# A change to a kernel

A Trainium2 kernel in raw Bass. Each change is traced through the code before it is run; then its result is given, and at the end why.

## The inputs

From the reference program:

~~~python
D_MODEL = 1024
BATCH = 1
SEQ = 256
DEPTH = 2
DEC_BATCH = 8
DEC_SEQ = 8
PAST_LEN = 2048
PAGE_SIZE = 128
D_MIX = D_MODEL
D_A = D_MIX // 2
N_A = 64
H_A = D_A // N_A
D_B = D_MIX - D_A
H_B = 4
DK_B = D_B // H_B
R_W = 64
R_A = 64
R_G = 128
RWKV_COLS = 3 * D_A + R_W + R_A + R_G
MLSTM_COLS = 4 * D_B + 2 * H_B
IN_COLS = RWKV_COLS + MLSTM_COLS
RWKV_SPLITS = [D_A, 2 * D_A, 3 * D_A, 3 * D_A + R_W, 3 * D_A + R_W + R_A]
MLSTM_SPLITS = [2 * D_B, 3 * D_B, 4 * D_B, 4 * D_B + H_B]
CONV_W = 4
CHUNK = 64
D_FF = 2816
ALPHA = (2.0 * DEPTH) ** 0.25
BETA = (8.0 * DEPTH) ** -0.25
LN_EPS = 1e-5
GN_EPS = 64e-5
MH_EPS = 1e-6
kernel_name = 'hymba_rwkv7_mlstm_macaron_deepnorm_step'
~~~

The reference program's inputs, by name, type and shape:

~~~text
x_prompt: float32 [1, 256, 1024]
x_sample: float32 [8, 8, 1024]
state_shift: float32 [2, 8, 1792]
state_wkv: float32 [2, 8, 8, 64, 64]
state_conv: float32 [2, 8, 3, 1024]
state_C: float32 [2, 8, 4, 128, 128]
state_n: float32 [2, 8, 4, 128]
state_m: float32 [2, 8, 4]
ffn1_wg: float32 [2, 1024, 2816]
ffn1_wu: float32 [2, 1024, 2816]
ffn1_wd: float32 [2, 2816, 1024]
ln1_g: float32 [2, 1024]
ln1_b: float32 [2, 1024]
w_in: float32 [2, 1024, 3848]
mu_shift: float32 [2, 1792]
w0: float32 [2, 512]
w2: float32 [2, 64, 512]
a0: float32 [2, 512]
a2: float32 [2, 64, 512]
g2: float32 [2, 128, 512]
k_k: float32 [2, 512]
k_a: float32 [2, 512]
r_k: float32 [2, 8, 64]
gn_g: float32 [2, 512]
gn_b: float32 [2, 512]
conv_w: float32 [2, 4, 1024]
conv_b: float32 [2, 1024]
i_bias: float32 [2, 4]
f_bias: float32 [2, 4]
mh_g: float32 [2, 512]
w_out: float32 [2, 1024, 1024]
ln2_g: float32 [2, 1024]
ln2_b: float32 [2, 1024]
ffn2_wg: float32 [2, 1024, 2816]
ffn2_wu: float32 [2, 1024, 2816]
ffn2_wd: float32 [2, 2816, 1024]
ln3_g: float32 [2, 1024]
ln3_b: float32 [2, 1024]
~~~

## The kernel

This version passes the check below. Parts that the changes do not touch are left out, as marked.

~~~python
import math
from contextlib import ExitStack
import concourse.bass as bass
from concourse import mybir
ALU = mybir.AluOpType
ACT = mybir.ActivationFunctionType
F32 = mybir.dt.float32
F32R = mybir.dt.float32r
AX_X = mybir.AxisListType.X
P = 128
NEG = -1e30
E_HALF = math.exp(-0.5)
class Signal:
    def __init__(self, sem, n, head=0):
        self.sem, self.n, self.head = sem, n, head
    def by(self, L, k):
        return L * self.n + (self.head + k)
def hymba_kernel(nc, I, O):
    DEPTH, DM, FF = I["ffn1_wg"].shape
# ... lines 20 to 22 left out
    T = TP + TS
    HA, NA = I["state_wkv"].shape[2:4]
    HB, DK = I["state_C"].shape[2:4]
    CW = I["conv_w"].shape[1]
    DA, DB = HA * NA, HB * DK
# ... lines 28 to 32 left out
    KT = DM // P
    NFF = FF // P
    CH = 64
    NPC = TP // CH
    NCH = NPC + 1
    NJ = DA // P
    NRW = 3 * NJ + 2
    NQK = 2 * DB // P
    NIN = NQK + 2 * HB + NRW
    RCOLS = I["mu_shift"].shape[1]
    GCOL = RCOLS + 4 * DB
    LEAD = CW - 1
    SEG = LEAD + ST
    S0C = LEAD + TP
    W = S0C + SB * SEG
# ... lines 48 to 50 left out
    RS = 4
    NUP, NDN = 2 * NFF, NFF // 2
    FFN = NUP + 2 * NDN
    U1 = 0
    WI = U1 + FFN
    WO = WI + NIN
    U2 = WO + KT
    NPOS = U2 + FFN
    LOOK = 3
# ... lines 60 to 66 left out
    with ExitStack() as ctx:
        def sb(name, shape, dt=F32):
            return ctx.enter_context(nc.sbuf_tensor(name, shape, dt))
        def signal(name, n, head=0):
            return Signal(ctx.enter_context(nc.semaphore(name)), n, head)
        raw = sb("raw", [P, RS, KT * P])
        with ExitStack() as rings:
# ... lines 74 to 80 stand in the diff
        spare = sb("spare", [P, 2 * KT * T])
        z = sb("z", [P, KT, T])
        ident = sb("ident", [P, P])
        ones = sb("ones", [P, P])
        means = sb("means", [P, P])
        headones = sb("headones", [P, P])
# ... lines 87 to 101 left out
        V_CW = V_CB + NQK
        NV1 = V_CW + CW * NQK
        V_LN = NV1
        NV2 = 6 * KT
        vec = sb("vec", [P, NV1 + NV2])
# ... lines 107 to 113 stand in the diff
            n = math.prod(dims)
            assert at + n <= of.shape[1], (at, dims)
            v = of[0:rows, at:at + n]
            if len(dims) == 1:
                return v
            names = " ".join(f"d{i}" for i in range(len(dims)))
            return v.rearrange(f"p ({names}) -> p {names}", **{f"d{i}": d for i, d in enumerate(dims)})
        FB = 16000 + RCOLS + 2 * DB
        silu = area(FB, 2, T)
# ... lines 123 to 128 stand in the diff
        hist_shift = area(16000, P, rows=SB * NRW)
        hist_conv = area(16000 + P, 2, P, rows=HALF)
        xrows = area(OPEN, NTT, DM)
# ... lines 132 to 178 left out
        slot = lambda c: (c + 1) % NCH
# ... lines 180 to 209 left out
        PART = [slice(q * CH, (q + 1) * CH) for q in range(2)]
        bank = [ctx.enter_context(nc.psum_tensor(f"bank{i}", [P, 512], F32)) for i in range(8)]
        raw_in = [signal(f"raw_in{s}", 0) for s in range(RS)]
        hi_ready = signal("hi_ready", NPOS)
        lo_ready = signal("lo_ready", NPOS)
        used = signal("used", NPOS)
# ... lines 216 to 222 left out
        x_ready = signal("x_ready", 3 * KT)
        silu_ready = signal("silu_ready", 2 * NFF)
        up_done = signal("up_done", 2 * NFF, 2)
        hl_done = signal("hl_done", 2 * NFF, 2)
        z_ready = signal("z_ready", 3 * KT)
        sq_ready = signal("sq_ready", 3 * KT)
        group_ready = signal("group_ready", 3)
        stats_ready = signal("stats_ready", 3)
        msq_ready = signal("msq_ready", 3)
# ... lines 232 to 237 stand in the diff
        vec_turned = signal("vec_turned", 1)
        vec_ready = signal("vec_ready", 1)
        hist_in = signal("hist_in", 48)
# ... lines 241 to 254 left out
        m_out = signal("m_out", 32)
# ... lines 256 to 296 left out
        n_out = signal("n_out", 48)
# ... lines 298 to 328 left out
        wkv_left = signal("wkv_left", 32)
# ... lines 330 to 357 left out
        def bcast(ap, dim, n):
            sh = list(ap.shape)
            sh[dim] = n
            return ap.broadcast_to(sh)
# ... lines 362 to 369 left out
        def heads4(b, at=0):
# ... lines 371 to 1524 left out
        def memory_term(pool, L, j):
            own = bcast(bmask[:, :].rearrange("p (b o) -> p b o", o=1), 2, NA)
            for q in range(2):
                src = bcast(bkt[NPC][:, j, q:q + 1, :], 1, SB)
                last = pool.tensor_tensor(bktm[j][q], src, own, ALU.mult)
            last.then_inc(memory_terms.sem, 1)
        def pool_mixers(pool, L):
# ... lines 1532 to 1595 left out
            dma(lay(O["p_n"]).rearrange("l b h d -> (l b h) d"), nrow[0:HB, :]).then_inc(n_out.sem, 16)
            dma(lay(O["s_n"]).rearrange("l b h d -> (l b h) d"), nrow[HB:HB + SB * HB, :]).then_inc(n_out.sem, 16)
            pool.wait_ge(sw_ready.sem, sw_ready.by(L, NJ + 1))
            carry(pool)
            dma(lay(O["p_wkv"]).rearrange("l b (j q) v k -> (q v) (l b j) k", q=2), pwkv_out[:, :, :]).then_inc(
                wkv_left.sem, 16)
            dma(lay(O["s_wkv"]).rearrange("l b (j q) v k -> (q v) (l b j) k", q=2),
                wkv_out[:, :, :, :].rearrange("p b j k -> p (b j) k")).then_inc(wkv_left.sem, 16)
        def slot_of(L, p):
            return (L * NPOS + p) % RS
        def each(eng, first, count, body):
            turns = count // RS
            if turns > 1:
                with eng.Fori(0, turns) as i:
                    for u in range(RS):
                        body(first + u, i)
            else:
                for u in range(RS * turns):
                    body(first + u, 0)
            for u in range(RS * turns, count):
                body(first + u, 0)
# ... lines 1617 to 1622 stand in the diff
                   I["x_sample"].rearrange("b t d -> (b t) d")]
            for n, (_, rows) in enumerate(TT):
                sp.dma_start(xrows[0:rows, n, :], tok[n]).then_inc(rows_in[n].sem, 16)
            for L in range(DEPTH):
                def load(p, i, src):
                    slot = slot_of(L, p)
                    dst = raw[:, slot, :].rearrange("p (k n) -> p k n", n=src.shape[-1])
                    if L or p >= RS:
                        sp.wait_ge(lo_ready.sem, lo_ready.by(L, RS * i + p - RS + 1))
                    sp.dma_start(dst, src).then_inc(raw_in[slot].sem, 16)
                def columns(w, col, n=P):
                    return w[bass.ds(L, 1), :, bass.ds(col, n)].rearrange("l (k p) n -> p (l k) n", p=P)
                def ffn(base, wg, wu, wd):
                    def up(p, i):
                        d = p - base
                        src = columns(wg if d % 2 == 0 else wu, (i * (RS // 2) + d // 2) * P)
                        load(p, i, src)
# ... lines 1640 to 1642 left out
                    for half in range(2):
                        first = base + NUP + half * NDN
                        def down(p, i):
                            src = wd[bass.ds(L, 1), bass.ds((i * RS + (p - first)) * 2 * P, 2 * P),
# ... lines 1647 to 1681 left out
        def three_passes(pe, out, slot, at, hi, lo, start, stop):
            w_hi, w_lo = whi[:, slot, at:at + P], wlo[:, slot, at:at + P]
            pe.matmul(out, w_hi, hi, start=start, stop=False)
            pe.matmul(out, w_hi, lo, start=False, stop=False)
            return pe.matmul(out, w_lo, hi, start=False, stop=stop)
        @block.tensor
        def _(pe):
            pe.wait_ge(ident_ready.sem, 1)
            for n, (at, rows) in enumerate(TT):
                pe.wait_ge(rows_in[n].sem, 16)
                for k in range(KT):
                    mm = pe.transpose(bank[k][:, at:at + rows], xrows[0:rows, n, k * P:(k + 1) * P],
# ... lines 1694 to 1696 left out
            for L in range(DEPTH):
# ... lines 1698 to 1702 left out
                def early_chunk(p, out):
# ... lines 1704 to 1708 left out
                    last.then_inc(used.sem, 1)
                def first_chunks(base, which, outs):
                    for n in range(LOOK):
                        pe.wait_ge(lo_ready.sem, lo_ready.by(L, base + n + 1))
                    before = KT * (which - 1)
                    for k in range(KT + 1):
                        if k < KT:
                            pe.wait_ge(xh_ready.sem, xh_ready.by(L, before + k + 1))
                            for n in range(LOOK):
                                slot = slot_of(L, base + n)
                                for w in (whi, wlo):
                                    pe.matmul(outs[n], w[:, slot, k * P:(k + 1) * P], xh[:, k, :],
                                              start=(k == 0 and w is whi), stop=False)
                        if k:
                            pe.wait_ge(x_ready.sem, x_ready.by(L, before + k))
                            for n in range(LOOK):
                                last = pe.matmul(outs[n], whi[:, slot_of(L, base + n), (k - 1) * P:k * P],
# ... lines 1726 to 1731 stand in the diff
                    order = [*range(NJ, KT), *range(NJ)]
                    for n in range(LOOK):
                        pe.wait_ge(lo_ready.sem, lo_ready.by(L, WO + n + 1))
                    for k in order:
                        if k < NJ:
                            pe.wait_ge(ya_split.sem, ya_split.by(L, k + 1))
                        for n in range(LOOK):
                            last = three_passes(pe, bank[WO_BANKS[n]][:, 0:T], slot_of(L, WO + n), k * P, xh[:, k, :],
                                                xl[:, k, :], k == order[0], k == order[-1])
                            if k == order[-1]:
                                last.then_inc(used.sem, 1)
                def ln_sums_of_group(which):
                    pe.wait_ge(group_ready.sem, group_ready.by(L, which + 1))
                    for out, src in zip(LN_SUMS[which], (zsum, sqsum)):
                        pe.matmul(out[:, 0:T], means[:, :], src, start=True, stop=False)
                def ln_sums(which):
                    sums = LN_SUMS[which]
                    for o in range(GROUP[which], KT):
                        pe.wait_ge(z_ready.sem, z_ready.by(L, which * KT + o + 1))
                        pe.matmul(sums[0][:, 0:T], means[:, :], z[:, o, :], start=False, stop=(o == KT - 1))
                        pe.wait_ge(sq_ready.sem, sq_ready.by(L, which * KT + o + 1))
                        mm = pe.matmul(sums[1][:, 0:T], means[:, :], sq[:, o, :], start=False, stop=(o == KT - 1))
                    mm.then_inc(stats_ready.sem, 1)
                def ffn(base, f, which):
                    def up(p, i):
                        d = p - base
# ... lines 1758 to 1783 stand in the diff
                                pe.wait_ge(hl_done.sem, hl_done.by(L, f * NFF + 2 * RS * i + 2 * (p - first) + 2))
                            for k2 in range(2):
                                k = 2 * RS * i + 2 * (p - first) + k2
                                for o in range(4):
                                    hid = lambda t: (t[:, k, :] if isinstance(i, int) else
                                                     t[:, bass.ds(k, 1), :].rearrange("p k t -> p (k t)"))
                                    last = three_passes(
                                        pe, banks[o], slot_of(L, p), (4 * k2 + o) * P, hid(hh), hid(hl),
                                        p == first and k2 == 0, p == first + NDN - 1 and k2 == 1)
                            last.then_inc(used.sem, 1)
                        down(first, 0)
# ... lines 1795 to 1804 stand in the diff
                for i in range(2):
                    last = turn(pe, bank[7][:, i * HALF:(i + 1) * HALF], hist_conv[:, i, :])
                last.then_inc(hist_turned.sem, 1)
# ... lines 1808 to 1834 left out
                for p in range(WO + LOOK, WO + KT):
                    if p == WO + 3:
                        pe.wait_ge(sw_ready.sem, sw_ready.by(L, NJ + 1))
# ... lines 1838 to 1845 stand in the diff
                for half in range(2):
                    for k in range(4):
                        last = pe.transpose(bank[2 * n + half][0:rows, k * P:(k + 1) * P],
                                            x[:, 4 * half + k, at:at + rows], ident[:, :])
                    last.then_inc(end_turned.sem, 1)
        @block.scalar
        def _(act):
            act.wait_ge(ident_ready.sem, 1)
            act.activation(early, ident[0:1, 0:1], ACT.Copy)
            for L in range(DEPTH):
                def split_hi(p, i=0):
                    slot = slot_of(L, p)
                    act.wait_ge(raw_in[slot].sem, 16 * (i + (L * NPOS + p) // RS + 1))
                    if L or p >= RS:
                        act.wait_ge(used.sem, used.by(L, RS * i + p - RS + 1))
                    act.activation(whi[:, slot, :], raw[:, slot, :], ACT.Copy).then_inc(hi_ready.sem, 1)
                def squares(first, last, which):
# ... lines 1863 to 1876 stand in the diff
                        act.wait_ge(norm_ready.sem, norm_ready.by(L, which * KT + o + 1))
                        if not last_norm:
                            act.activation(xh[:, o, :], z[:, o, :], ACT.Identity,
                                           bias=vec[:, g0 + KT + o:g0 + KT + o + 1]).then_inc(xh_ready.sem, 1)
                    for o in range(KT):
                        act.activation(x[:, o, :], z[:, o, :], ACT.Identity,
                                       bias=vec[:, g0 + KT + o:g0 + KT + o + 1]).then_inc(xf_ready.sem, 1)
                def ffn(base, f, which, follow):
                    def up(p, i):
                        split_hi(p + LOOK, i)
                        d = p - base
                        if d % 2:
                            pair = (RS // 2) * i + d // 2
                            act.wait_ge(used.sem, used.by(L, RS * i + p))
# ... lines 1891 to 1909 stand in the diff
                        act.activation(xh[:, k, :], x[:, k, :], ACT.Copy).then_inc(x0_hi.sem, 1)
                        if k in (3, 6):
                            split_hi(k // 3 - 1)
                    split_hi(2)
# ... lines 1914 to 1943 left out
                        second_exponents(act, L)
                    if t == 24:
                        copy_gate_columns(act, L)
# ... lines 1947 to 1958 stand in the diff
                act.activation(xrows[0:rows, n, 4 * P:8 * P], bank[2 * n + 1][0:rows, :], ACT.Copy).then_inc(
                    end_high.sem, 1)
        @block.vector
        def _(dve):
            dve.nop().then_inc(up_done.sem, 2)
            dve.nop().then_inc(hl_done.sem, 2)
# ... lines 1965 to 1967 left out
            for L in range(DEPTH):
                def split_lo(p, i=0):
                    slot = slot_of(L, p)
                    dve.wait_ge(hi_ready.sem, hi_ready.by(L, RS * i + p + 1))
                    dve.tensor_tensor(wlo[:, slot, :], raw[:, slot, :], whi[:, slot, :].bitcast(F32),
                                      ALU.subtract).then_inc(lo_ready.sem, 1)
                def residual(first, last, which, c, b0, done):
                    dve.wait_ge(xf_ready.sem, xf_ready.by(L, which * KT))
                    for o in range(first, last):
                        dve.wait_ge(used.sem, used.by(L, done(o)))
# ... lines 1978 to 1991 stand in the diff
                        dve.tensor_tensor(z[:, o:o + 2, :], z[:, o:o + 2, :],
                                          bcast(mean.rearrange("p (k t) -> p k t", k=1), 1, 2), ALU.subtract)
                    dve.drain()
                    dve.wait_ge(rstd_ready.sem, rstd_ready.by(L, which + 1))
                    g0 = V_LN + which * 2 * KT
                    last_norm = L == DEPTH - 1 and which == 2
                    def low(o):
                        dve.wait_ge(xh_ready.sem, xh_ready.by(L, which * KT + o + 1))
                        dve.scalar_tensor_tensor(out=xl[:, o, :], in0=z[:, o, :],
                                                 scalar=vec[:, g0 + KT + o:g0 + KT + o + 1],
                                                 in1=xh[:, o, :].bitcast(F32), op0=ALU.add,
                                                 op1=ALU.subtract).then_inc(x_ready.sem, 1)
                    for o in range(KT):
                        dve.scalar_tensor_tensor(out=z[:, o, :], in0=z[:, o, :], scalar=vec[:, g0 + o:g0 + o + 1],
                                                 in1=rstd, op0=ALU.mult, op1=ALU.mult).then_inc(norm_ready.sem, 1)
                        if o + 6 < KT:
                            dve.tensor_tensor(z[:, o + 6, :], z[:, o + 6, :], mean, ALU.subtract)
                        dve.drain()
                        if o and not last_norm:
                            low(o - 1)
                    if not last_norm:
                        low(KT - 1)
                def ffn(base, f, which, follow):
                    def up(p, i):
                        split_lo(p + LOOK, i)
                        d = p - base
                        if d % 2:
                            s = (d // 2) % 2
                            pair = f * NFF + (RS // 2) * i + d // 2
# ... lines 2021 to 2047 stand in the diff
                ffn(U1, 0, 0, range(WI, WI + LOOK))
                presets(dve, L)
                for t in range(NIN):
                    if t + LOOK < NIN:
                        split_lo(WI + t + LOOK)
# ... lines 2053 to 2083 left out
                vector_mixers(dve, L, split_lo)
                def mixed(p):
                    residual(p, p + 1, 1, 1.0 / ALPHA, WO_BANKS[p % 4], lambda o: WO + o + 1)
                split_lo(WO + LOOK)
                for p in range(LOOK):
# ... lines 2089 to 2098 stand in the diff
                dve.tensor_copy(xrows[0:rows, n, 0:4 * P], bank[2 * n][0:rows, :]).then_inc(end_low.sem, 1)
        @block.gpsimd
        def _(pool):
            make_identity(pool)
            for k in range(KT):
                pool.wait_ge(x0_hi.sem, k + 1)
                pool.tensor_tensor(xl[:, k, :], x[:, k, :], xh[:, k, :].bitcast(F32), ALU.subtract).then_inc(
                    x0_low.sem, 1)
            for L in range(DEPTH):
                start_layer(pool, L)
# ... lines 2109 to 2115 stand in the diff
                    with pool.Fori(0, NFF // 2) as i:
                        one(0, i)
                        one(1, i)
                def group_sums(which):
                    for o in range(1, GROUP[which]):
# ... lines 2121 to 2125 left out
                    last.then_inc(group_ready.sem, 1)
# ... lines 2127 to 2131 left out
                pool.wait_ge(xf_ready.sem, xf_ready.by(L, KT))
# ... lines 2133 to 2144 left out
def kernel(**inputs):
# ... lines 2146 to 2154 left out
    for name, like in _OUTS:
# ... lines 2156 to 2158 left out
        outs[name] = nc.dram_tensor(f"out_{name}", shape, F32, kind="ExternalOutput").ap()
# ... lines 2160 to 2162 left out
~~~

## The check

Each version is built for the chip and then run in the instruction-level simulator with its race detector on. The run must end, and the outputs must be finite and agree with the reference within bounds. A version can fail by a data race, a semaphore race, a deadlock, NaN or inf, wrong values, a read of memory that it has not written, or a refusal by the build. The simulator fills memory that was never written with NaN and refuses most reads of bytes that still belong to an earlier tile.

## Change 1, to the kernel above

~~~diff
--- before.py
+++ after.py
@@ -74,7 +74,10 @@
             whi = rings.enter_context(nc.sbuf_tensor("whi", [P, RS, KT * P], F32R))
             wlo = rings.enter_context(nc.sbuf_tensor("wlo", [P, RS, KT * P], F32R))
         ring = sb("ring", [P, 2 * RS * KT * P])
-        x = sb("x", [P, KT, T])
+        with ExitStack() as unscaled:
+            rhi = unscaled.enter_context(nc.sbuf_tensor("rhi", [P, KT, T + 2], F32R))
+        xwide = sb("x", [P, KT, T + 2])
+        x = xwide[:, :, 0:T]
         with ExitStack() as split:
             xh = split.enter_context(nc.sbuf_tensor("xh", [P, KT, T], F32R))
             xl = split.enter_context(nc.sbuf_tensor("xl", [P, KT, T], F32R))
@@ -107,7 +110,9 @@
         with ExitStack() as hidden:
             hh = hidden.enter_context(nc.sbuf_tensor("hh", [P, NFF, T], F32R))
             hl = hidden.enter_context(nc.sbuf_tensor("hl", [P, NFF, T], F32R))
-        SCW = 27840
+            between = hidden.enter_context(nc.sbuf_tensor("between", [P, 24256 - 2 * NFF * T], F32))
+            rlo = hidden.enter_context(nc.sbuf_tensor("rlo", [P, KT, T + 2], F32R))
+        SCW = 27824
         scratch = sb("scratch", [P, SCW])
         OPEN = 2 * NFF * T
         def area(at, *dims, rows=P, of=scratch):
@@ -123,6 +128,8 @@
         hval = area(FB + 2 * T, 2, T)
         sq = area(FB + 4 * T, KT, T)
         mean, var, rstd, zsum, sqsum = (area(FB + (4 + KT + i) * T, T) for i in range(5))
+        assert FB + (9 + KT) * T <= 24256
+        scaled_g, scaled_u, root = (area(16384 + i * (T + 2), T + 2) for i in range(3))
         vrow1 = area(OPEN, P)
         vrow2 = area(OPEN + P, P)
         HALF = SB * LEAD * NQK // 2
@@ -232,6 +239,10 @@
         var_ready = signal("var_ready", 3)
         rstd_ready = signal("rstd_ready", 3)
         norm_ready = signal("norm_ready", 3 * KT)
+        gb_hi = signal("gb_hi", 0)
+        gb_lo = signal("gb_lo", 0)
+        scaled_ready = signal("scaled_ready", 0)
+        hh_ready = signal("hh_ready", 0)
         xh_ready = signal("xh_ready", 3 * KT)
         xf_ready = signal("xf_ready", 3 * KT)
         vrows_in = signal("vrows_in", 16 * 17)
@@ -1617,6 +1628,16 @@
         LN_SUMS = [(bank[4], bank[5]), (bank[0], bank[1]), (bank[4], bank[5])]
         WO_BANKS = (5, 7, 6, 4)
         GROUP = (4, KT - 1, 4)
+        RAW = {(0, 1): 0, (1, 0): 1, (1, 1): 2}
+        RAW_BANKS = (5, 7, 6)
+        RAW_SUMS = (bank[4], bank[0])
+        def bank_of(L, f, d):
+            return bank[RAW_BANKS[d]] if (L, f) in RAW and d < LOOK else bank[d % RS]
+        def sums_of(L, which):
+            return RAW_SUMS if which == 1 or (which == 2 and L + 1 < DEPTH) else LN_SUMS[which]
+        def gain_and_bias(which):
+            g0 = V_LN + which * 2 * KT
+            return vec[:, g0:g0 + 2 * KT].rearrange("p (s k) -> p k s", s=2)
         @block.sync
         def _(sp):
             tok = [I["x_prompt"][0, 0:P, :], I["x_prompt"][0, P:2 * P, :],
@@ -1726,6 +1747,46 @@
                                                  xl[:, k - 1, :], start=False, stop=(k == KT))
                                 if k == KT:
                                     last.then_inc(used.sem, 1)
+                def raw_chunks(base, f):
+                    which = 2 * f - 1
+                    before = KT * which
+                    for n in range(LOOK):
+                        pe.wait_ge(lo_ready.sem, lo_ready.by(L, base + n + 1))
+                    pe.wait_ge(z_ready.sem, z_ready.by(L, before + (KT - 1 if f else 4)))
+                    pe.wait_ge(gb_hi.sem, RAW[L, f] + 1)
+                    pe.wait_ge(gb_lo.sem, RAW[L, f] + 1)
+                    for k in range(KT + 1):
+                        if k == 4:
+                            pe.wait_ge(z_ready.sem, z_ready.by(L, before + KT))
+                            pe.wait_ge(group_ready.sem, group_ready.by(L, which + 1))
+                            for out, src in zip(RAW_SUMS, (zsum, sqsum)):
+                                pe.matmul(out[:, 0:T], means[:, :], src, start=True, stop=False)
+                            for o in range(GROUP[which], KT):
+                                pe.matmul(RAW_SUMS[0][:, 0:T], means[:, :], z[:, o, :], start=False, stop=(o == KT - 1))
+                                pe.wait_ge(sq_ready.sem, sq_ready.by(L, before + o + 1))
+                                mm = pe.matmul(RAW_SUMS[1][:, 0:T], means[:, :], sq[:, o, :], start=False,
+                                               stop=(o == KT - 1))
+                            mm.then_inc(stats_ready.sem, 1)
+                        if k < KT:
+                            pe.wait_ge(xh_ready.sem, xh_ready.by(L, before + k + 1))
+                            for n in range(LOOK):
+                                slot = slot_of(L, base + n)
+                                for w in (whi, wlo):
+                                    pe.matmul(bank_of(L, f, n)[:, 0:T + 2], w[:, slot, k * P:(k + 1) * P], rhi[:, k, :],
+                                              start=(k == 0 and w is whi), stop=False)
+                        if k:
+                            pe.wait_ge(x_ready.sem, x_ready.by(L, before + k))
+                            for n in range(LOOK):
+                                last = pe.matmul(bank_of(L, f, n)[:, 0:T + 2],
+                                                 whi[:, slot_of(L, base + n), (k - 1) * P:k * P],
+                                                 rlo[:, k - 1, :], start=False, stop=(k == KT))
+                                if k == KT:
+                                    last.then_inc(used.sem, 1)
+                def chunk_of_raw(p, i, out):
+                    pe.wait_ge(lo_ready.sem, lo_ready.by(L, RS * i + p + 1))
+                    for k in range(KT):
+                        last = three_passes(pe, out, slot_of(L, p), k * P, rhi[:, k, :], rlo[:, k, :], k == 0, k == KT - 1)
+                    last.then_inc(used.sem, 1)
                 def first_mixes():
                     pe.wait_ge(sw_ready.sem, sw_ready.by(L, NJ))
                     pe.wait_ge(yb_split.sem, yb_split.by(L, 1))
@@ -1758,26 +1819,39 @@
                         if d % 2 == 0:
                             pe.wait_ge(up_done.sem, up_done.by(L, f * NFF + (RS // 2) * i + d // 2 - 1))
                         chunk_of_columns(p, i, bank[d % RS][:, 0:T])
+                    def up_raw(p, i):
+                        d = p - base
+                        if d % 2 == 0:
+                            pe.wait_ge(up_done.sem, up_done.by(L, f * NFF + (RS // 2) * i + d // 2 - 1))
+                        chunk_of_raw(p, i, bank[d % RS][:, 0:T + 2])
                     pe.wait_ge(up_done.sem, up_done.by(L, f * NFF))
-                    if L == 0 and f == 0:
+                    if (L, f) in RAW:
+                        raw_chunks(base, f)
+                        for d in range(LOOK, 2 * RS):
+                            if d == RS:
+                                pe.wait_ge(var_ready.sem, var_ready.by(L, 2 * f))
+                            if d == 2 * RS - 1:
+                                pe.wait_ge(up_done.sem, up_done.by(L, f * NFF + 2))
+                            chunk_of_raw(base + d, 0, bank[d % RS][:, 0:T + 2])
+                        each(pe, base + 2 * RS, NUP - 2 * RS, up_raw)
+                    else:
                         early_chunk(base, bank[0][:, 0:T])
-                        for p in range(base + 1, base + LOOK):
+                        for p in range(base + 1, base + RS):
                             up(p, 0)
-                    else:
-                        first_chunks(base, 2 * f, [bank[n][:, 0:T] for n in range(LOOK)])
-                    up(base + LOOK, 0)
-                    each(pe, base + RS, NUP - RS, up)
+                        each(pe, base + RS, NUP - RS, up)
                     if f == 0:
                         pe.wait_ge(vrows_in.sem, vrows_in.by(L, 16 * 17))
-                        pe.transpose(bank[7][:, 0:NV1], vrow1[0:NV1, :], ident[0:NV1, 0:NV1])
-                        pe.transpose(bank[7][:, NV1:NV1 + NV2], vrow2[0:NV2, :],
+                        pe.wait_ge(up_done.sem, up_done.by(L, NFF - 1))
+                        pe.transpose(bank[0][:, 0:NV1], vrow1[0:NV1, :], ident[0:NV1, 0:NV1])
+                        pe.transpose(bank[0][:, NV1:NV1 + NV2], vrow2[0:NV2, :],
                                      ident[0:NV2, 0:NV2]).then_inc(vec_turned.sem, 1)
-                        pe.wait_ge(vec_ready.sem, vec_ready.by(L, 1))
                     for half in range(2):
                         first = base + NUP + half * NDN
                         banks = [bank[4 * (1 - half) + o][:, 0:T] for o in range(4)]
                         if half:
                             pe.wait_ge(up_done.sem, up_done.by(L, (f + 1) * NFF))
+                            if f == 0:
+                                pe.wait_ge(vec_ready.sem, vec_ready.by(L, 1))
                         def down(p, i, c=None):
                             pe.wait_ge(lo_ready.sem, lo_ready.by(L, RS * i + p + 1))
                             if half == 0:
@@ -1795,10 +1869,12 @@
                         each(pe, first + 1, 2 * RS, down)
                         if half:
                             pe.wait_ge(consts.sem, 1)
-                            ln_sums_of_group(which)
+                            if (L, which) != (0, 2):
+                                ln_sums_of_group(which)
                         down(first + 2 * RS + 1, 0)
                         down(first + 2 * RS + 2, 0)
-                    ln_sums(which)
+                    if (L, which) != (0, 2):
+                        ln_sums(which)
                 ffn(U1, 0, 0)
                 pe.wait_ge(hist_in.sem, hist_in.by(L, 48))
                 turn(pe, bank[6][:, 0:SB * NRW], hist_shift[:, :])
@@ -1838,8 +1914,6 @@
                     if p - WO >= 4:
                         pe.wait_ge(z_ready.sem, z_ready.by(L, KT + p - WO - 3))
                     chunk_of_columns(p, 0, bank[WO_BANKS[(p - WO) % 4]][:, 0:T])
-                ln_sums_of_group(1)
-                ln_sums(1)
                 ffn(U2, 1, 2)
             pe.wait_ge(xf_ready.sem, DEPTH * 3 * KT)
             for n, (at, rows) in enumerate(TT):
@@ -1863,14 +1937,24 @@
                     for o in range(first, last):
                         act.wait_ge(z_ready.sem, z_ready.by(L, which * KT + o + 1))
                         act.activation(sq[:, o, :], z[:, o, :], ACT.Square).then_inc(sq_ready.sem, 1)
-                def layer_norm(which):
+                def gain_and_bias_hi(which):
+                    act.activation(rhi[:, :, T:T + 2], gain_and_bias(which), ACT.Copy).then_inc(gb_hi.sem, 1)
+                def raw_hi(first, last, which):
+                    g0 = V_LN + which * 2 * KT
+                    for o in range(first, last):
+                        act.wait_ge(z_ready.sem, z_ready.by(L, which * KT + o + 1))
+                        act.activation(rhi[:, o, 0:T], z[:, o, :], ACT.Identity,
+                                       scale=vec[:, g0 + o:g0 + o + 1]).then_inc(xh_ready.sem, 1)
+                def root_of_variance(which, rstd):
                     act.activation(early, sq[0:1, 0, 0:1], ACT.Ln)
                     act.wait_ge(stats_ready.sem, stats_ready.by(L, which + 1))
-                    act.activation(rstd, LN_SUMS[which][0][:, 0:T], ACT.Square).then_inc(msq_ready.sem, 1)
+                    act.activation(rstd, sums_of(L, which)[0][:, 0:T], ACT.Square).then_inc(msq_ready.sem, 1)
                     act.wait_ge(var_ready.sem, var_ready.by(L, which + 1))
                     act.activation(rstd, var, ACT.Ln)
                     act.drain()
                     act.activation(rstd, rstd, ACT.Exp, scale=-0.5).then_inc(rstd_ready.sem, 1)
+                def layer_norm(which):
+                    root_of_variance(which, rstd)
                     g0 = V_LN + which * 2 * KT
                     last_norm = L == DEPTH - 1 and which == 2
                     for o in range(KT):
@@ -1891,19 +1975,73 @@
                             act.wait_ge(up_done.sem, up_done.by(L, f * NFF + pair - 1))
                             act.activation(silu[:, (d // 2) % 2, :], bank[(d - 1) % RS][:, 0:T], ACT.Silu).then_inc(
                                 silu_ready.sem, 1)
-                    for p in range(base, base + RS):
-                        up(p, 0)
-                    each(act, base + RS, NUP - RS, up)
-                    if f == 0:
+                    def hidden_hi(k, i=0):
+                        s = k % 2
+                        act.wait_ge(up_done.sem, up_done.by(L, f * NFF + (RS // 2) * i + k + 1))
+                        at = (hh[:, k, :] if isinstance(i, int) else
+                              hh[:, bass.ds((RS // 2) * i + k, 1), :].rearrange("p k t -> p (k t)"))
+                        act.activation(at, hval[:, s, :], ACT.Copy).then_inc(hh_ready.sem, 1)
+                    def up_raw(p, i):
+                        r = RAW[L, f]
+                        d = p - base
+                        if d:
+                            split_hi(p + LOOK, i)
+                        if d % 2:
+                            pair = (RS // 2) * i + d // 2
+                            act.wait_ge(scaled_ready.sem, r * NFF + pair + 1)
+                            act.wait_ge(up_done.sem, up_done.by(L, f * NFF + pair - 1))
+                            act.activation(silu[:, (d // 2) % 2, :], scaled_g[:, 0:T], ACT.Silu,
+                                           bias=scaled_g[:, T + 1:T + 2]).then_inc(silu_ready.sem, 1)
+                            if d == 3 and f == 1:
+                                act.wait_ge(wkv_left.sem, wkv_left.by(L, 32))
+                                act.wait_ge(n_out.sem, n_out.by(L, 48))
+                                act.wait_ge(m_out.sem, m_out.by(L, 32))
+                            if d > 1:
+                                hidden_hi(d // 2 - 1, i)
+                    def normed(o):
+                        g0 = V_LN + (2 * f - 1) % 3 * 2 * KT
+                        act.wait_ge(norm_ready.sem, norm_ready.by(L, (2 * f - 1) * KT + o + 1))
+                        act.activation(x[:, o, :], z[:, o, :], ACT.Identity, bias=vec[:, g0 + KT + o:g0 + KT + o + 1],
+                                       scale=vec[:, g0 + o:g0 + o + 1]).then_inc(xf_ready.sem, 1)
+                    def vectors():
                         act.wait_ge(vec_turned.sem, vec_turned.by(L, 1))
-                        act.activation(vec[:, :], bank[7][:, 0:NV1 + NV2], ACT.Copy).then_inc(vec_ready.sem, 1)
-                    each(act, base + NUP + LOOK, NDN, split_hi)
+                        act.activation(vec[:, :], bank[0][:, 0:NV1 + NV2], ACT.Copy).then_inc(vec_ready.sem, 1)
+                    raw_next = (L, f) == (0, 1)
+                    if (L, f) in RAW:
+                        for p in range(base, base + RS):
+                            up_raw(p, 0)
+                        each(act, base + RS, NUP - RS, up_raw)
+                        hidden_hi(NFF - 1)
+                        act.wait_ge(used.sem, used.by(L, base + NUP))
+                        for n in range(NDN):
+                            split_hi(base + NUP + LOOK + n)
+                            if n < 4:
+                                normed(2 * n)
+                                normed(2 * n + 1)
+                            if n == 4 and f == 0:
+                                act.drain()
+                                vectors()
+                    else:
+                        for p in range(base, base + RS):
+                            up(p, 0)
+                        each(act, base + RS, NUP - RS, up)
+                        vectors()
+                        each(act, base + NUP + LOOK, NDN, split_hi)
+                    if raw_next:
+                        gain_and_bias_hi(which)
                     squares(0, 4, which)
+                    if raw_next:
+                        raw_hi(0, 4, which)
                     each(act, base + NUP + NDN + LOOK, NDN - LOOK, split_hi)
                     for p in follow:
                         split_hi(p)
                     squares(4, KT, which)
-                    layer_norm(which)
+                    if raw_next:
+                        raw_hi(4, KT, which)
+                        split_hi(NPOS + LOOK)
+                        root_of_variance(which, root[:, 0:T])
+                    else:
+                        layer_norm(which)
                 if L == 0:
                     for k in range(KT):
                         act.wait_ge(x0_ready.sem, k + 1)
@@ -1947,12 +2085,16 @@
                 scalar_mixers(act, L, split_hi)
                 split_hi(WO + LOOK)
                 split_hi(WO + LOOK + 1)
+                gain_and_bias_hi(1)
                 squares(0, LOOK, 1)
+                raw_hi(0, LOOK, 1)
                 split_hi(WO + LOOK + 2)
                 for p in range(LOOK, KT):
                     split_hi(WO + p + LOOK)
                     squares(p, p + 1, 1)
-                layer_norm(1)
+                    raw_hi(p, p + 1, 1)
+                split_hi(U2 + LOOK)
+                root_of_variance(1, root[:, 0:T])
                 ffn(U2, 1, 2, range(NPOS, NPOS + LOOK) if L + 1 < DEPTH else [])
             for n, (_, rows) in enumerate(TT):
                 act.wait_ge(end_turned.sem, 2 * n + 2)
@@ -1978,14 +2120,35 @@
                         dve.scalar_tensor_tensor(out=z[:, o, :], in0=bank[b0 + (o - first) % 4][:, 0:T], scalar=c,
                                                  in1=x[:, o, :], op0=ALU.mult, op1=ALU.add).then_inc(
                             z_ready.sem, 1)
-                def layer_norm(which):
+                def variance(which, rstd):
                     eps = LN_EPS / ALPHA ** 2
-                    sums = [b[:, 0:T] for b in LN_SUMS[which]]
+                    sums = [b[:, 0:T] for b in sums_of(L, which)]
                     dve.wait_ge(msq_ready.sem, msq_ready.by(L, which + 1))
                     dve.scalar_tensor_tensor(out=var, in0=sums[1], scalar=eps, in1=rstd,
                                              op0=ALU.add, op1=ALU.subtract)
                     dve.drain()
                     dve.tensor_scalar(var, var, eps, None, ALU.max).then_inc(var_ready.sem, 1)
+                    return sums
+                def gain_and_bias_lo(which, r):
+                    dve.wait_ge(gb_hi.sem, r + 1)
+                    dve.tensor_tensor(rlo[:, :, T:T + 2], gain_and_bias(which), rhi[:, :, T:T + 2].bitcast(F32),
+                                      ALU.subtract).then_inc(gb_lo.sem, 1)
+                def raw_lo(first, last, which):
+                    g0 = V_LN + which * 2 * KT
+                    for o in range(first, last):
+                        dve.wait_ge(xh_ready.sem, xh_ready.by(L, which * KT + o + 1))
+                        dve.scalar_tensor_tensor(out=rlo[:, o, 0:T], in0=z[:, o, :], scalar=vec[:, g0 + o:g0 + o + 1],
+                                                 in1=rhi[:, o, 0:T].bitcast(F32), op0=ALU.mult,
+                                                 op1=ALU.subtract).then_inc(x_ready.sem, 1)
+                def mean_of_root(which):
+                    sums = variance(which, root[:, 0:T])
+                    dve.tensor_copy(root[:, T:T + 2], ones[:, 0:2])
+                    dve.wait_ge(rstd_ready.sem, rstd_ready.by(L, which + 1))
+                    dve.scalar_tensor_tensor(out=mean, in0=sums[0], scalar=-1.0, in1=root[:, 0:T], op0=ALU.mult,
+                                             op1=ALU.mult)
+                    dve.drain()
+                def layer_norm(which):
+                    sums = variance(which, rstd)
                     dve.tensor_copy(mean, sums[0])
                     dve.drain()
                     for o in range(0, KT - 2, 2):
@@ -2021,27 +2184,69 @@
                             dve.wait_ge(used.sem, used.by(L, RS * i + p + 1))
                             dve.wait_ge(silu_ready.sem, silu_ready.by(L, pair + 1))
                             dve.wait_ge(hl_done.sem, hl_done.by(L, pair - 1))
-                            if f == 1 and d == 1:
-                                dve.wait_ge(wkv_left.sem, wkv_left.by(L, 32))
-                                dve.wait_ge(n_out.sem, n_out.by(L, 48))
-                                dve.wait_ge(m_out.sem, m_out.by(L, 32))
                             k = (RS // 2) * i + d // 2
                             out = (hh[:, k, :] if isinstance(i, int) else
                                    hh[:, bass.ds(k, 1), :].rearrange("p k t -> p (k t)"))
                             dve.tensor_tensor(out, silu[:, s, :], bank[d % RS][:, 0:T], ALU.mult)
                             dve.tensor_tensor(hval[:, s, :], silu[:, s, :], bank[d % RS][:, 0:T], ALU.mult).then_inc(
                                 up_done.sem, 1)
-                    for p in range(base, base + RS):
-                        up(p, 0)
-                    each(dve, base + RS, NUP - RS, up)
+                    def up_raw(p, i):
+                        r = RAW[L, f]
+                        if p > base:
+                            split_lo(p + LOOK, i)
+                        d = p - base
+                        s = (d // 2) % 2
+                        pair = (RS // 2) * i + d // 2
+                        scaled = scaled_u if d % 2 else scaled_g
+                        dve.wait_ge(used.sem, used.by(L, RS * i + p + 1))
+                        dve.tensor_tensor(scaled, bank_of(L, f, d)[:, 0:T + 2], root, ALU.mult)
+                        dve.drain()
+                        mm = dve.scalar_tensor_tensor(out=scaled[:, 0:T], in0=mean, scalar=scaled[:, T:T + 1],
+                                                      in1=scaled[:, 0:T], op0=ALU.mult, op1=ALU.add)
+                        if d % 2 == 0:
+                            mm.then_inc(scaled_ready.sem, 1)
+                        else:
+                            dve.drain()
+                            dve.wait_ge(silu_ready.sem, silu_ready.by(L, f * NFF + pair + 1))
+                            dve.wait_ge(hl_done.sem, hl_done.by(L, f * NFF + pair - 1))
+                            dve.scalar_tensor_tensor(out=hval[:, s, :], in0=scaled[:, 0:T], scalar=scaled[:, T + 1:T + 2],
+                                                     in1=silu[:, s, :], op0=ALU.add, op1=ALU.mult).then_inc(
+                                up_done.sem, 1)
+                    def normed(o):
+                        spread = lambda t: bcast(t.rearrange("p (k t) -> p k t", k=1), 1, 2)
+                        dve.tensor_tensor(z[:, o:o + 2, :], z[:, o:o + 2, :], spread(root[:, 0:T]), ALU.mult)
+                        dve.drain()
+                        dve.tensor_tensor(z[:, o:o + 2, :], z[:, o:o + 2, :], spread(mean), ALU.add).then_inc(
+                            norm_ready.sem, 2)
+                    raw_next = (L, f) == (0, 1)
                     c = 0.5 / ALPHA
-                    each(dve, base + NUP + LOOK, NDN, split_lo)
+                    if (L, f) in RAW:
+                        for p in range(base, base + RS):
+                            up_raw(p, 0)
+                        each(dve, base + RS, NUP - RS, up_raw)
+                        for n in range(NDN):
+                            split_lo(base + NUP + LOOK + n)
+                            if n < 4:
+                                normed(2 * n)
+                    else:
+                        for p in range(base, base + RS):
+                            up(p, 0)
+                        each(dve, base + RS, NUP - RS, up)
+                        each(dve, base + NUP + LOOK, NDN, split_lo)
                     residual(0, 4, which, c, 4, lambda o: base + NUP + NDN)
+                    if raw_next:
+                        gain_and_bias_lo(which, 1)
+                        raw_lo(0, 4, which)
                     each(dve, base + NUP + NDN + LOOK, NDN - LOOK, split_lo)
                     for p in follow:
                         split_lo(p)
                     residual(4, KT, which, c, 0, lambda o: base + FFN)
-                    layer_norm(which)
+                    if raw_next:
+                        raw_lo(4, KT, which)
+                        split_lo(NPOS + LOOK)
+                        mean_of_root(which)
+                    else:
+                        layer_norm(which)
                 if L == 0:
                     for p in range(LOOK):
                         split_lo(p)
@@ -2089,10 +2294,15 @@
                     mixed(p)
                 split_lo(WO + LOOK + 1)
                 split_lo(WO + LOOK + 2)
+                gain_and_bias_lo(1, RAW[L, 1])
+                raw_lo(0, LOOK - 1, 1)
                 for p in range(LOOK, KT):
+                    split_lo(WO + p + LOOK)
                     mixed(p)
-                    split_lo(WO + p + LOOK)
-                layer_norm(1)
+                    raw_lo(p - 1, p, 1)
+                raw_lo(KT - 1, KT, 1)
+                split_lo(U2 + LOOK)
+                mean_of_root(1)
                 ffn(U2, 1, 2, range(NPOS, NPOS + LOOK) if L + 1 < DEPTH else [])
             for n, (_, rows) in enumerate(TT):
                 dve.wait_ge(end_turned.sem, 2 * n + 1)
@@ -2109,7 +2319,10 @@
                 def hidden_lo(f):
                     def one(k, i):
                         pair = f * NFF + k + 2 * i
-                        pool.wait_ge(up_done.sem, up_done.by(L, pair + 1))
+                        if (L, f) in RAW:
+                            pool.wait_ge(hh_ready.sem, RAW[L, f] * NFF + k + 2 * i + 1)
+                        else:
+                            pool.wait_ge(up_done.sem, up_done.by(L, pair + 1))
                         at = lambda t: (t[:, bass.ds(k + 2 * i, 1), :].rearrange("p k t -> p (k t)"))
                         pool.tensor_tensor(at(hl), hval[:, k % 2, :], at(hh).bitcast(F32), ALU.subtract).then_inc(
                             hl_done.sem, 1)
~~~

### Trace

1. Hunks in order.
- rhi is declared over x. x becomes a [P,8,320] view of xwide [P,8,322].
- rlo is placed after hh, hl and `between`. SCW goes from 27840 to 27824.
- scaled_g, scaled_u and root sit at scratch 16384.
- New semaphores: gb_hi, gb_lo, scaled_ready, hh_ready.
- Helper tables: RAW banks 5,7,6; RAW sums in banks 4 and 0.
- PE: raw_chunks, chunk_of_raw, up_raw; vector transposes move to bank 0; some LN sums are skipped.
- ACT: raw_hi, root_of_variance, hidden_hi, normed, vectors. The three output-DMA waits move here.
- DVE: raw_lo, mean_of_root, up_raw, normed; WO loop reordered.
- Pool: hidden_lo waits on hh_ready.

2. Space. T = 256+64 = 320, KT = 8, NFF = 22. x grows by 8*2*4 = 64 bytes per partition; scratch shrinks by 16*4 = 64. The net is zero. RCOLS = 1792 and 2*DB = 1024, so FB = 18816 and FB+17*320 = 24256: the new assert holds with equality. hh and hl take 14080 words and `between` 10176, so rlo covers 24256..26832, inside 27824. The scaled trio covers 16384..17350, above hist_conv (16128..16384) and below FB. Left-out areas may use these words or the last 16; that cannot be settled from the print.

3. Algebra. `gain_and_bias` gives column T the gain and T+1 the bias. The bank then holds W(gz), Wg, Wb. `scaled = bank * root`, with root = (rstd, 1, 1); then `mean*scaled[T] + scaled`, where mean = -mu*rstd. Adding scaled[T+1] gives W(LN(z)). ACT adds it as the Silu bias; DVE adds it before multiplying by silu. `normed` rebuilds z*rstd+mean, then gain and bias. The values agree.

4. Does rhi destroy x too early? Row o of rhi is exactly row o of xwide. raw_hi(o) waits z_ready(o+1), given by the residual that read x[o]. Gain columns lie in the pad. x is rewritten by `normed` after `act.wait_ge(used.sem, used.by(L, base + NUP))`, when every up matmul on rhi has finished; raw_lo's reads precede through x_ready and PE. This closes.

5. Banks, f=1. WO uses 5,7,6,4,5,7,6,4. raw_chunks waits z_ready KT+7, so the second 5,7,6 are read. Bank 4 is written at k==4 after z_ready 8. For L=1, f=0, before = -8: the wait for 4 frees banks 4..7 and the wait for 8 frees 0..3. Different accumulation groups stay in different banks, which matters because the Trainium skill's PSUM page says a start clears the whole bank's bits on the quadrants its output touches, here all 128 partitions.

6. Later up banks. d=3 uses bank 3; d=4 uses bank 0 after `var_ready.by(L, 2 * f)`, when DVE has read the square sum. d=5,6 use banks 1,2, since d=1,2 were in 7,6. d=7 reuses bank 3 after two pairs are done. In the loop, d=8, i=0 waits for 3 pairs: pair 2 (d=4,5) is read. At i=8, d=8 it waits for 19 pairs, freeing d=36,37 before d=40. Bank 4 is read by mean_of_root before any up_done, and half 0 needs hl_done. All closed. 322 fp32 is 1288 bytes, within a bank.

7. Vector transposes in bank 0. The last user is d=40, pair 20; `up_done.by(L, NFF - 1)` covers 21 pairs. ACT reads it; half 1, banks 0..3, waits vec_ready. In the raw layer ACT reaches vectors() at n==4 after split_hi needing used base+48, which half 0 supplies; PE waits for vec_ready only at half 1, after used base+55. No cycle. The old vec is still read by `normed`; `act.drain()` precedes the overwrite.

8. Hidden pipeline. Could hval be overwritten early? Pair writes slot pair%2 after hl_done shows pair-2, which follows hh_ready pair-2, which follows ACT's read. hidden_hi indices: 0 at d=3; 1,2 at i=0; 19,20 at i=9; then 21. That is 22 increments, matching `RAW[L, f] * NFF + k + 2 * i + 1`. scaled_g has one buffer: its next write follows the odd-d wait on silu_ready, so ACT has read it. In `up_raw` the DVE operations that depend on each other by read after write have drains between them.

9. Splits. raw ups cover base+4..base+46; base+3 is split early by `split_hi(U2 + LOOK)` or `split_hi(NPOS + LOOK)`. The latter is p=173 at L=0: slot 1, waiting used 170, the end of layer 0. slot_of(1,3) = 173%4 = 1 agrees. The n loop gives base+47..57 and `each` base+58..65. No gap or double.

10. Reordered WO loop. At p=3 DVE waits for split_hi(WO+6), which ACT issues after raw_hi(0..2), all from mixed(0..2). At p=7 ACT needs z_ready 7 first, given by mixed(6) one trip earlier. raw_lo(p-1) needs xh_ready p, issued by ACT before squares(p). No cycle. gb_hi waits are 1, 2, 3 in program order.

11. Counters. norm_ready rises by 2 four times per raw norm; xf_ready gets 8 from normed. For L=1, f=0, the wait by(1,-8+o+1) equals 17..24, and g0 uses (-1)%3 = 2. residual(which=0) at L=1 waits xf_ready 24, all normed. Statistics: skipped sums at (0,2) are done by raw_chunks with GROUP[-1] = 4, group_ready 3. stats_ready keeps one per norm. z is overwritten by DVE normed only after rstd_ready, hence after PE, ACT and pool reads.

12. Moved waits. wkv_left, n_out and m_out now guard hh in ACT at d==3, before hidden_hi(0). root, rlo, the scaled buffers and the first hval write come earlier. Whether the DMA sources (nrow, wkv_out and pwkv_out among them) lie under those words stands in left-out lines. The printed old order wrote silu and sq unguarded, so it only shows FB..FB+2T and FB+4T onward. Open.

13. Pool. The printed wait `xf_ready.by(L, KT)` needs only norm 0. A left-out wait for a later xf_ready before hidden_lo would now deadlock, but none is printed.

14. Operands. Gain columns are [P,8,2] on both sides; scale and bias are [P,1]; each DVE operation has at most one PSUM input. Legal as far as the pages state.

15. No printed line yields a fault. The riskiest new access is rhi over x, closed by the z_ready wait before and the used wait after. Residual risk is scratch overlap in unseen areas (race) and unseen pool waits. The forecast is a pass.

Verdict before the run: it passes the check (chance of passing: 72 in 100).

### Result

The version passed the check. It also gave the right result on a Trainium2 chip.

## Why change 1 passed

A near version failed with a data race:

~~~text
PsumBankConflict: PSUM bank conflict (core 0): Activation READ(bank5) and the earlier DVE READ(bank5) both use PSUM bank 5, partitions 0-31, and nothing orders them: the earlier instruction is DVE instruction #514 and engine Activation is only synchronized with DVE instructions through #512.
Prior Instruction I-13144 : DVE TensorTensor wait:S[used]>=105 out=[dt.float32@scratch_set+16384:[[27824, 128], [1, 320]]] in=[dt.float32@bank5_set:[[512, 128], [1, 320]], dt.float32@scratch_set+23296:[[27824, 128], [1, 320]]] op=AluOpType.mult 
[cut]
~~~

From that version to this one (the hunks that bear on the fault; 7 others are left out):

~~~diff
--- before.py
+++ after.py
@@ -130,6 +130,5 @@
         mean, var, rstd, zsum, sqsum = (area(FB + (4 + KT + i) * T, T) for i in range(5))
         assert FB + (9 + KT) * T <= 24256
-        scaled_g, scaled_u = (area(16384 + i * T, T) for i in range(2))
-        edge = area(16384 + 2 * T, RS, 2)
+        scaled_g, scaled_u, root = (area(16384 + i * (T + 2), T + 2) for i in range(3))
         vrow1 = area(OPEN, P)
         vrow2 = area(OPEN + P, P)
@@ -243,5 +242,4 @@
         gb_hi = signal("gb_hi", 0)
         gb_lo = signal("gb_lo", 0)
-        edge_ready = signal("edge_ready", 0)
         scaled_ready = signal("scaled_ready", 0)
         hh_ready = signal("hh_ready", 0)
@@ -1994,6 +1991,6 @@
                             act.wait_ge(scaled_ready.sem, r * NFF + pair + 1)
                             act.wait_ge(up_done.sem, up_done.by(L, f * NFF + pair - 1))
-                            act.activation(silu[:, (d // 2) % 2, :], scaled_g, ACT.Silu,
-                                           bias=edge[:, (d - 1) % RS, 1:2]).then_inc(silu_ready.sem, 1)
+                            act.activation(silu[:, (d // 2) % 2, :], scaled_g[:, 0:T], ACT.Silu,
+                                           bias=scaled_g[:, T + 1:T + 2]).then_inc(silu_ready.sem, 1)
                             if d == 3 and f == 1:
                                 act.wait_ge(wkv_left.sem, wkv_left.by(L, 32))
@@ -2002,7 +1999,4 @@
                             if d > 1:
                                 hidden_hi(d // 2 - 1, i)
-                        act.wait_ge(used.sem, used.by(L, RS * i + p + 1))
-                        act.activation(edge[:, d % RS, :], bank_of(L, f, d)[:, T:T + 2], ACT.Copy).then_inc(
-                            edge_ready.sem, 1)
                     def normed(o):
                         g0 = V_LN + (2 * f - 1) % 3 * 2 * KT
@@ -2147,10 +2142,12 @@
                                                  op1=ALU.subtract).then_inc(x_ready.sem, 1)
                 def mean_of_root(which):
-                    sums = variance(which)
+                    sums = variance(which, root[:, 0:T])
+                    dve.tensor_copy(root[:, T:T + 2], ones[:, 0:2])
                     dve.wait_ge(rstd_ready.sem, rstd_ready.by(L, which + 1))
-                    dve.scalar_tensor_tensor(out=mean, in0=sums[0], scalar=-1.0, in1=rstd, op0=ALU.mult, op1=ALU.mult)
+                    dve.scalar_tensor_tensor(out=mean, in0=sums[0], scalar=-1.0, in1=root[:, 0:T], op0=ALU.mult,
+                                             op1=ALU.mult)
                     dve.drain()
                 def layer_norm(which):
-                    sums = variance(which)
+                    sums = variance(which, rstd)
                     dve.tensor_copy(mean, sums[0])
                     dve.drain()
@@ -2203,21 +2200,20 @@
                         scaled = scaled_u if d % 2 else scaled_g
                         dve.wait_ge(used.sem, used.by(L, RS * i + p + 1))
-                        dve.tensor_tensor(scaled, bank_of(L, f, d)[:, 0:T], rstd, ALU.mult)
-                        dve.wait_ge(edge_ready.sem, r * NUP + RS * i + d + 1)
+                        dve.tensor_tensor(scaled, bank_of(L, f, d)[:, 0:T + 2], root, ALU.mult)
                         dve.drain()
-                        mm = dve.scalar_tensor_tensor(out=scaled, in0=mean, scalar=edge[:, d % RS, 0:1], in1=scaled,
-                                                      op0=ALU.mult, op1=ALU.add)
+                        mm = dve.scalar_tensor_tensor(out=scaled[:, 0:T], in0=mean, scalar=scaled[:, T:T + 1],
+                                                      in1=scaled[:, 0:T], op0=ALU.mult, op1=ALU.add)
                         if d % 2 == 0:
                             mm.then_inc(scaled_ready.sem, 1)
                         else:
+                            dve.drain()
                             dve.wait_ge(silu_ready.sem, silu_ready.by(L, f * NFF + pair + 1))
                             dve.wait_ge(hl_done.sem, hl_done.by(L, f * NFF + pair - 1))
-                            dve.drain()
-                            dve.scalar_tensor_tensor(out=hval[:, s, :], in0=scaled, scalar=edge[:, d % RS, 1:2],
+                            dve.scalar_tensor_tensor(out=hval[:, s, :], in0=scaled[:, 0:T], scalar=scaled[:, T + 1:T + 2],
                                                      in1=silu[:, s, :], op0=ALU.add, op1=ALU.mult).then_inc(
                                 up_done.sem, 1)
                     def normed(o):
                         spread = lambda t: bcast(t.rearrange("p (k t) -> p k t", k=1), 1, 2)
-                        dve.tensor_tensor(z[:, o:o + 2, :], z[:, o:o + 2, :], spread(rstd), ALU.mult)
+                        dve.tensor_tensor(z[:, o:o + 2, :], z[:, o:o + 2, :], spread(root[:, 0:T]), ALU.mult)
                         dve.drain()
                         dve.tensor_tensor(z[:, o:o + 2, :], z[:, o:o + 2, :], spread(mean), ALU.add).then_inc(
~~~

The riskiest spot is the readout of an up bank. In the three raw feed-forwards each now carries 322 columns: 320 of product plus the gain and bias columns. In the near version two engines read them. DVE took `[:, 0:T]`, while ACT copied `[:, T:T + 2]` into `edge` after waiting only on the same `used` count. `edge_ready` was awaited after the DVE read, so it ordered DVE's use of `edge`, not the two bank reads.

The message shows the DVE half of this pair and names an Activation read of bank 5; the ACT instruction's own line is cut, but the copy into `edge` is the only printed ACT read of that bank here. The DVE TensorTensor waits `used`>=105. With U2 = 104 that is d=0 of the first raw feed-forward, whose bank is 5. ACT was synchronized only through #512, and the DVE read is #514.

The message states the conflict by bank and partitions, not by columns. The Trainium skill's PSUM page gives the rest: ScalarE and VectorE reads of one bank and quadrant collide even at disjoint columns. The page reports wrong data on the chip; no chip run of the near version is shown.

This version has one reader: `dve.tensor_tensor(scaled, bank_of(L, f, d)[:, 0:T + 2], root, ALU.mult)`. Ones in `root[:, T:T + 2]` carry the two columns through unscaled. ACT then takes `scaled_g` and its bias from SBUF after `scaled_ready`.

The trace in hindsight. The forecast rested on no printed line yielding a fault, and step 15 named `rhi` over `x` as the riskiest access. Steps 3 and 8 give the decisive data path (DVE scales the bank, ACT reads `scaled_g`), but no step asks whether ACT and DVE read one up bank together; steps 5 and 6 test only reuse by PE.

Recounted: 322 fp32 are 1288 bytes; hidden_hi gives 1 + 20 + 1 = 22; norm waits are 17..24; the area ends at 24256.

Steps 2, 12 and 13 left doubts on unprinted lines: scratch overlap, the moved output waits, the pool waits. The race-checked pass shows none of them failing in the simulator; the separate chip run gave the right result.

To carry over. When a matmul output gains extra columns for another engine's use, check that ScalarE and VectorE do not both read that PSUM bank unordered; disjoint columns do not separate them.
